# A change to a kernel

A Trainium2 kernel in raw Bass. Each change is traced through the code before it is run; then its result is given, and at the end why.

## The inputs

From the reference program:

~~~python
D_MODEL = 2048
BATCH = 1
SEQ = 256
DEPTH = 1
CHUNK = 64
NORM_EPS = 1e-6
RWKV_HEAD_DIM = 64
RWKV_HEADS = D_MODEL // RWKV_HEAD_DIM
RWKV_DECAY_LORA = 96
RWKV_AAA_LORA = 96
RWKV_GATE_LORA = 256
RWKV_GN_EPS = 64e-5
GDN_HEAD_DIM = 128
GDN_HEADS = D_MODEL // GDN_HEAD_DIM
GDN_CONV = 4
D_FF = -(-8 * D_MODEL // (3 * 256)) * 256
RWKV_SPLITS = (D_MODEL, D_MODEL, D_MODEL, RWKV_DECAY_LORA, RWKV_AAA_LORA, RWKV_GATE_LORA)
RWKV_COLS = sum(RWKV_SPLITS)
IN_SPLITS = (RWKV_COLS, 3 * D_MODEL, D_MODEL, GDN_HEADS, GDN_HEADS, D_MODEL, D_MODEL)
IN_COLS = sum(IN_SPLITS)
kernel_name = 'hybrid_rwkv7_gdn_sandwich_block'
_drawn_inputs = setup_inputs
def setup_inputs(seed: int = 0) -> dict:
    key = jax.random.key(seed)
    ks = jax.random.split(key, 26)
    L, D = DEPTH, D_MODEL
    nrm = lambda kk, shape, s: s * jax.random.normal(kk, shape, jnp.float32)
    gain = lambda kk, shape: 1.0 + nrm(kk, shape, 0.05)
    dt = jnp.exp(jax.random.uniform(ks[21], (L, GDN_HEADS), jnp.float32, math.log(1e-3), math.log(1e-1)))
    return {
        'x': nrm(ks[0], (BATCH, SEQ, D), 1.0),
        'norm_mix_pre': gain(ks[1], (L, D)),
        'norm_mix_post': gain(ks[2], (L, D)),
        'norm_ffn_pre': gain(ks[3], (L, D)),
        'norm_ffn_post': gain(ks[4], (L, D)),
        'w_in': nrm(ks[5], (L, D, IN_COLS), D ** -0.5),
        'rwkv_mix': jax.random.uniform(ks[6], (L, RWKV_COLS), jnp.float32),
        'rwkv_w0': jnp.linspace(-5.0, 1.0, D, dtype=jnp.float32)[None, :] + nrm(ks[7], (L, D), 0.1),
        'rwkv_w2': nrm(ks[8], (L, RWKV_DECAY_LORA, D), 0.1 * RWKV_DECAY_LORA ** -0.5),
        'rwkv_a0': nrm(ks[9], (L, D), 0.1),
        'rwkv_a2': nrm(ks[10], (L, RWKV_AAA_LORA, D), 0.1 * RWKV_AAA_LORA ** -0.5),
        'rwkv_g2': nrm(ks[11], (L, RWKV_GATE_LORA, D), RWKV_GATE_LORA ** -0.5),
        'rwkv_k_k': 0.85 + nrm(ks[12], (L, D), 0.05),
        'rwkv_k_a': gain(ks[13], (L, D)),
        'rwkv_r_k': nrm(ks[14], (L, RWKV_HEADS, RWKV_HEAD_DIM), 0.1),
        'rwkv_ln_w': gain(ks[15], (L, D)),
        'rwkv_ln_b': nrm(ks[16], (L, D), 0.02),
        'gdn_conv_w': nrm(ks[17], (L, GDN_CONV, 3 * D), GDN_CONV ** -0.5),
        'gdn_a_log': jnp.log(jax.random.uniform(ks[18], (L, GDN_HEADS), jnp.float32, 1.0, 16.0)),
        'gdn_dt_bias': dt + jnp.log(-jnp.expm1(-dt)),
        'gdn_norm_w': gain(ks[19], (L, GDN_HEAD_DIM)),
        'w_out': nrm(ks[20], (L, D, D), D ** -0.5),
        'ffn_w_gate': nrm(ks[22], (L, D, D_FF), D ** -0.5),
        'ffn_w_up': nrm(ks[23], (L, D, D_FF), D ** -0.5),
        'ffn_w_down': nrm(ks[24], (L, D_FF, D), D_FF ** -0.5),
    }
def setup_inputs(seed=0):
    import zlib
    import numpy as np
    out = dict(_drawn_inputs(seed))
    spreads = {}
    factors = {'rwkv_w2': 8.0, 'rwkv_k_k': 4.411, 'rwkv_ln_b': 5.102}
    for name, (base, spread) in spreads.items():
        noise = np.random.default_rng([zlib.crc32(name.encode()), seed]).standard_normal(out[name].shape)
        drawn = base * np.exp(spread * noise) if base else spread * noise
        out[name] = jnp.asarray(drawn.astype(out[name].dtype))
    for name, factor in factors.items():
        out[name] = (out[name] * factor).astype(out[name].dtype)
    return out
~~~

## The kernel

This version passes the check below. Parts that the changes do not touch are left out, as marked.

~~~python
from contextlib import ExitStack
import math
import numpy as np
import concourse.bass as bass
from concourse import mybir
F32 = mybir.dt.float32
F32R = mybir.dt.float32r
I32 = mybir.dt.int32
ALU = mybir.AluOpType
ACT = mybir.ActivationFunctionType
AX = mybir.AxisListType
P = 128
D = 2048
T = 256
NT = T // P
KC = D // P
NU = D // P
CH = 64
RH = 64
BK = 32
FF = 5632
FB = FF // 512
FKC = FF // P
LORA_W, LORA_A, LORA_G = 96, 96, 256
COL_LORA = 3 * D
COL_QKV = 3 * D + LORA_W + LORA_A + LORA_G
COL_Z = COL_QKV + 3 * D
COL_BETA = COL_Z + D
COL_GATE = COL_BETA + 32
NORM_EPS = 1e-6
GN_EPS = 64e-5
KAPPA = math.exp(-0.5)
PW = 384
QU = 24
QL = 16
LW = 480
QBUF = 4
LEAD = 2
FIRST = 18
(MIX_R, MIX_K, MIX_V, W0, A0, K_K, K_A, R_K) = range(8)
TAP = (8, 11, 16, 19)
NORM1, NORM2 = 14, 15
OMM, OKA, HW0, HA0 = 22, 25, 26, 27
NPAR = 28
class Steps:
    def __init__(self, sem, names):
        self.sem, self.names, self.n, self.next = sem, list(names), len(names), 0
        assert len(set(names)) == len(names)
    def at(self, name):
        assert self.names[self.next] == name, (name, self.names[self.next])
        self.next = (self.next + 1) % self.n
        return 1
    def after(self, name, unit=0, lag=0):
        return unit * self.n + (self.names.index(name) + 1 - lag * self.n)
    def step(self, name, ins):
        ins.then_inc(self.sem, self.at(name))
def rsqrt_names(tag):
    return [f"{tag}{i}" for i in range(11)]
def rsqrt(nc, dve, done, tag, unit, y, v, t, lag=0):
    names = iter(rsqrt_names(tag))
    def step(ins):
        name = next(names)
        done.step(name, ins)
        dve.wait_ge(done.sem, done.after(name, unit, lag))
    step(nc.vector.tensor_scalar(y.bitcast(I32), v.bitcast(I32), -0.5, 1597463007.0, ALU.mult, ALU.add))
    step(nc.vector.tensor_scalar(v, v, -0.5, None, ALU.mult))
    for _ in range(3):
        step(nc.vector.tensor_tensor(t, y, y, ALU.mult))
        step(nc.vector.tensor_tensor(t, t, v, ALU.mult))
        step(nc.vector.scalar_tensor_tensor(y, t, 1.5, y, ALU.add, ALU.mult))
def build(nc, a, out):
    with ExitStack() as ctx:
        def sb(name, shape, dt=F32, c=ctx):
            return c.enter_context(nc.sbuf_tensor(name, shape, dt))
        def sem(name):
            return ctx.enter_context(nc.semaphore(name))
        ps = ctx.enter_context(nc.psum_tensor("ps", [P, 8, 512], F32))
# ... lines 78 to 90 left out
        hi_ready, lo_ready = sem("hi_ready"), sem("lo_ready")
# ... lines 92 to 97 left out
        def mb(name, shape, dt=F32):
            return sb(name, shape, dt, mix_ctx)
        raw = [mb(f"raw{i}", [P, 8, PW]) for i in range(3)]
        pu = mb("pu", [P, NT, 3 * PW])
        hi = [mb(f"hi{i}", [P, 2, PW], F32R) for i in range(QBUF)]
        lo = [mb(f"lo{i}", [P, 2, PW], F32R) for i in range(QBUF)]
        tlw = mb("tlw", [LORA_W, T])
        tla = mb("tla", [LORA_A, T])
        tlg = mb("tlg", [P, 2, T])
        bg = mb("bg", [P, NT, 2, NU])
        up_masks = mb("up_masks", [P, 2, P])
        strict_up = up_masks[:, 0, :]
        cum_up = up_masks[:, 1, :]
        strict_lo = mb("strict_lo", [P, P])
        fold2 = mb("fold2", [P, 2, CH])
        lev = mb("lev", [P, 5, BK])
        eye = mb("eye", [P, BK])
        ones = mb("ones", [P, 1])
        halves = mb("halves", [P, 1])
        headsel = mb("headsel", [P, 2])
        eps4 = mb("eps4", [P, 4])
        st_scale = mb("st_scale", [P, 6])
        st_eps = mb("st_eps", [P, 6])
        restart = mb("restart", [P, T])
        gnw = mb("gnw", [P, P])
        def columns(j, u):
            if j == 0:
                return [u * P, D + u * P, 2 * D + u * P]
            if j == 1:
                return [COL_QKV + u * P, COL_QKV + D + u * P, COL_QKV + 2 * D + u * P]
            return [COL_Z + u * P, COL_GATE + u * P, COL_GATE + D + u * P]
        def load_unit_weights(sp, u):
            for i in range(6):
                j, half = i // 2, i % 2
                fill = 4 + i
                sp.wait_ge(lo_ready, 24 * u + (4 * fill - 8))
                for seg, col in enumerate(columns(j, u)):
                    sp.dma_start(raw[fill % 3][:, :, seg * P:(seg + 1) * P],
                                 w_in3[:, 8 * half:8 * half + 8, bass.ds(col, P)]
                                 ).then_inc(weights_in[fill % 3], 16)
        def count(u, q):
            return q if u is None else QU * u + (QL + q)
        def raw_quantum(u, q):
            if u is None:
                return raw[(q // 4) % 3][:].rearrange("p a b -> p (a b)")[:, LW * (q % 4):LW * (q % 4) + LW]
            return raw[(q // 4 + 1) % 3][:, 2 * (q % 4):2 * (q % 4) + 2, :]
        def split_of(tiles_, u, q):
            if u is None:
                return tiles_[q % QBUF][:].rearrange("p a b -> p (a b)")[:, 0:LW]
            return tiles_[q % QBUF][:]
        def split_hi(act, u, q):
            fill = q // 4 + (0 if u is None else 4)
            arrived = 48 * (fill // 3 + 1)
            act.wait_ge(weights_in[fill % 3], arrived if u is None else 96 * u + arrived)
            if not (u is None and q < QBUF):
                act.wait_ge(quantum_done, count(u, q + 1 - QBUF))
            nc.scalar.activation(split_of(hi, u, q), raw_quantum(u, q), ACT.Copy).then_inc(hi_ready, 1)
        def split_lo(dve, u, q):
            dve.wait_ge(hi_ready, count(u, q + 1))
            nc.vector.tensor_tensor(split_of(lo, u, q), raw_quantum(u, q),
                                    split_of(hi, u, q).bitcast(F32), ALU.subtract).then_inc(lo_ready, 1)
        def product(o, kc, t, high, low):
            xs = slice(t * P, (t + 1) * P)
            nc.tensor.matmul(o, xh[:, kc, xs], high, start=kc == 0, stop=False)
            nc.tensor.matmul(o, xh[:, kc, xs], low, start=False, stop=False)
            return nc.tensor.matmul(o, xl[:, kc, xs], high, start=False, stop=kc == KC - 1)
        def project(pe, u, q):
            j = q // 8
            if q % 8 == 0 and not (isinstance(u, int) and u + j == 0):
                pe.wait_ge(pass_out, 3 * u + (2 + j))
            pe.wait_ge(lo_ready, count(u, q + 1))
            for k in range(2):
                for t in range(NT):
                    last = product(ps[:, 6 + t, 0:PW], 2 * (q % 8) + k, t, hi[q % QBUF][:, k, :], lo[q % QBUF][:, k, :])
            last.then_inc(quantum_done, 1)
        def project_lora(pe, q):
            pe.wait_ge(lo_ready, count(None, q + 1))
            for t in range(NT):
                last = product(ps[:, 4 + t, 0:LW], q, t, split_of(hi, None, q), split_of(lo, None, q))
            last.then_inc(quantum_done, 1)
        def take_out(act, u, j):
            act.wait_ge(quantum_done, count(u, 8 * (j + 1)))
            for t in range(NT):
                last = nc.scalar.activation(pu[:, t, (j % 3) * PW:(j % 3 + 1) * PW], ps[:, 6 + t, 0:PW], ACT.Copy)
            last.then_inc(pass_out, 1)
        def pass_columns(u, j):
            return 3 * u + (3 + j)
        G8 = range(KC // 2)
        pre_dve = Steps(sem("pre_dve"), ["par", "var0"] + rsqrt_names("rs0_") + ["xs0", "var1"] + rsqrt_names("rs1_") + ["xs1"]
                        + [f"lo{g}" for g in G8]
                        + ["omm", "oka", "hw0", "ha0", "lomm0", "lomm1", "lomm2", "lomm3", "gnw"]
                        + ["shift0", "shift1", "shift2", "shift3", "tlg", "beta", "y", "ymax", "yabs", "sp", "g"])
        pre_act = Steps(sem("pre_act"), ["ss0", "ss1"] + [f"hi{g}" for g in G8]
                        + ["un0", "un1", "un2", "un3", "tlw", "tla", "tlg", "beta", "alog", "exp", "ln"])
        pre_pe = Steps(sem("pre_pe"), ["par"] + [f"x{g}" for g in G8] + ["lora"])
        def transpose_x_pe(pe, done, src, read_out, groups=G8):
            for g in groups:
                if g >= 4:
                    pe.wait_ge(read_out.sem, read_out.after(f"lo{g - 4}"))
                for k in range(2):
                    for t in range(NT):
                        last = nc.tensor.transpose(ps[:, g % 4, k * T + t * P:k * T + (t + 1) * P],
                                                   src[:, t, (2 * g + k) * P:(2 * g + k + 1) * P], ident[:])
                done.step(f"x{g}", last)
        def transpose_x_act(act, done, turned, weight, groups=G8):
            for g in groups:
                act.wait_ge(turned.sem, turned.after(f"x{g}"))
                for k in range(2):
                    kc = 2 * g + k
                    last = nc.scalar.activation(xh[:, kc, :], ps[:, g % 4, k * T:(k + 1) * T], ACT.Copy,
                                                scale=par[:, weight, kc:kc + 1])
                done.step(f"hi{g}", last)
        def transpose_x_dve(dve, done, high, weight, groups=G8):
            for g in groups:
                dve.wait_ge(high.sem, high.after(f"hi{g}"))
                for k in range(2):
                    kc = 2 * g + k
                    last = nc.vector.scalar_tensor_tensor(
                        xl[:, kc, :], ps[:, g % 4, k * T:(k + 1) * T], par[:, weight, kc:kc + 1],
                        xh[:, kc, :].bitcast(F32), ALU.mult, ALU.subtract)
                done.step(f"lo{g}", last)
        w2s = mb("w2s", [LORA_W, P])
        a2s = mb("a2s", [LORA_A, P])
# ... lines 221 to 223 left out
        def load_lora(eng, u):
            eng.dma_start(w2s[:], a["rwkv_w2"][0][:, bass.ds(u * P, P)]).then_inc(lora_in, 16)
            eng.dma_start(a2s[:], a["rwkv_a2"][0][:, bass.ds(u * P, P)]).then_inc(lora_in, 16)
        def load_gate(eng, u):
            g2 = a["rwkv_g2"][0].rearrange("(k p) n -> p k n", p=P)
            eng.dma_start(g2s[:], g2[:, :, bass.ds(u * P, P)]).then_inc(gate_in, 16)
        def load_lnw(eng, u):
            eng.dma_start(lnw[:], a["rwkv_ln_w"][0][bass.ds(u * P, P)].partition_broadcast(P)).then_inc(lnw_in, 16)
        def load_lnb(eng, u):
            eng.dma_start(lnb[:], a["rwkv_ln_b"][0][bass.ds(u * P, P)].partition_broadcast(P)).then_inc(lnb_in, 16)
        N_SMALL = 7
        N_ROWS = 14
        with ExitStack() as c1:
            def tb(name, shape, dt=F32):
                return sb(name, shape, dt, c1)
            xt = tb("xt", [P, NT, D])
            junk = tb("junk", [P, D])
# ... lines 241 to 254 left out
            def rows(v):
                return v.rearrange("(u p) -> u p", p=P)
            mix = a["rwkv_mix"][0]
            with nc.Block() as block:
                @block.sync
                def _(sp):
                    for t in range(NT):
                        sp.dma_start(xt[:, t, :], a["x"][0][t * P:(t + 1) * P, :]).then_inc(x_in[t], 16)
                    for fill in range(4):
                        if fill >= 3:
                            sp.wait_ge(lo_ready, 4 * fill - 8)
                        for at, col, n in ((0, COL_LORA, 224), (224, COL_LORA + 224, 224), (448, COL_BETA, 32)):
                            to = raw[fill % 3][:].rearrange("p a b -> p (a b)")[:, 0:4 * LW]
                            sp.dma_start(to.rearrange("p (k n) -> p k n", k=4)[:, :, at:at + n],
                                         w_in3[:, 4 * fill:4 * fill + 4, col:col + n]
                                         ).then_inc(weights_in[fill % 3], 16)
                    load_unit_weights(sp, 0)
                @block.gpsimd
                def _(pool):
                    made = [0]
                    def chain(ins):
                        made[0] += 1
                        ins.then_inc(masks_made, 1)
                        pool.wait_ge(masks_made, made[0])
                    def keep(tile, pattern, base, cm, op=ALU.is_ge, fill=0.0):
                        chain(nc.gpsimd.affine_select(out=tile, in_=tile, compare_op=op, fill=fill, base=base,
                                                      pattern=pattern, channel_multiplier=cm))
                    def chunks(tile):
                        return tile.rearrange("p (b j) -> p b j", j=CH)
                    chain(nc.gpsimd.memset(ident[:], 0.0))
                    keep(ident[:], [[-1, P]], 0, 1, ALU.not_equal, 1.0)
# ... lines 286 to 293 left out
                    def fold(dst, tile):
                        chain(nc.gpsimd.tensor_tensor(dst, tile[:, 0:BK], tile[:, BK:2 * BK], ALU.add))
                        for q in (2, 3):
                            chain(nc.gpsimd.tensor_tensor(dst, dst, tile[:, BK * q:BK * q + BK], ALU.add))
# ... lines 298 to 303 left out
                        keep(v[:, :, 0, :], [[-2 * m, nb], [0, m]], -m, 1)
                        keep(v[:, :, 0, :], [[2 * m, nb], [0, m]], 2 * m - 1, -1)
                        fold(lev[:, i, :], wide)
                    fold(eye[:], ident)
                    chain(nc.gpsimd.memset(ones[:], 1.0))
                    chain(nc.gpsimd.memset(halves[:], 0.5))
                    chain(nc.gpsimd.memset(headsel[:], 1.0))
                    keep(headsel[:, 0:1], [[0, 1]], RH - 1, -1)
                    keep(headsel[:, 1:2], [[0, 1]], -RH, 1)
                    chain(nc.gpsimd.memset(restart[:], 1.0))
                    chain(nc.gpsimd.memset(restart[:].rearrange("p (c j) -> p c j", j=CH)[:, :, 0:1], 0.0))
                    nc.gpsimd.memset(eps4[:, 0:2], 1e-6)
                    nc.gpsimd.memset(eps4[:, 2:4], 4e-6)
                    nc.gpsimd.memset(st_scale[:, 0:4], 1.0 / RH)
                    nc.gpsimd.memset(st_scale[:, 4:6], 1.0 / P)
                    nc.gpsimd.memset(st_eps[:, 0:4], GN_EPS)
                    nc.gpsimd.memset(st_eps[:, 4:6], NORM_EPS)
                @block.scalar
                def _(act):
                    A, D_, Pe = pre_act, pre_dve, pre_pe
                    vecs = [mix[0:D], mix[D:2 * D], mix[2 * D:3 * D], a["rwkv_w0"][0], a["rwkv_a0"][0],
                            a["rwkv_k_k"][0], a["rwkv_k_a"][0], a["rwkv_r_k"][0].rearrange("h n -> (h n)")]
                    act.dma_start(prow[1][96:112, :], rows(a["norm_mix_pre"][0])).then_inc(rows_in, 16)
                    act.dma_start(prow[1][112:128, :], rows(a["norm_ffn_pre"][0])).then_inc(rows_in, 16)
                    conv = a["gdn_conv_w"][0]
                    for i in range(2):
                        act.dma_start(prow[1][48 * i:48 * i + 48, :], rows(conv[i])).then_inc(rows_in, 16)
                        act.dma_start(prow[2][48 * i:48 * i + 48, :], rows(conv[2 + i])).then_inc(rows_in, 16)
                    for i, v in enumerate(vecs):
                        act.dma_start(prow[0][16 * i:16 * i + 16, :], rows(v)).then_inc(rows_in, 16)
                    for t in range(NT):
                        act.wait_ge(x_in[t], 16)
                        if t:
                            act.wait_ge(A.sem, A.after("ss0"))
                        A.step(f"ss{t}", nc.scalar.activation(junk[:], xt[:, t, :], ACT.Square,
                                                              accum_out=ss[:, t:t + 1]))
                    for q in range(QBUF):
                        split_hi(act, None, q)
                    transpose_x_act(act, A, Pe, NORM1)
                    split_hi(act, None, QBUF)
                    with nc.allow_non_contiguous_dma(reason="a few hundred single values"):
                        for i, (c0, n) in enumerate(lora_cols):
                            act.dma_start(lmix[0:n, i:i + 1],
                                          mix[3 * D + c0:3 * D + c0 + n].rearrange("(p a) -> p a", a=1)
                                          ).then_inc(small_in, 16)
                    act.dma_start(alog[:], a["gdn_a_log"][0].partition_broadcast(P)).then_inc(small_in, 16)
                    act.dma_start(dtb[:], a["gdn_dt_bias"][0].partition_broadcast(P)).then_inc(small_in, 16)
                    act.dma_start(gnw[:], a["gdn_norm_w"][0].partition_broadcast(P)).then_inc(small_in, 16)
                    for q in range(5, QL):
                        split_hi(act, None, q)
                    load_lora(act, 0)
                    load_gate(act, 0)
                    load_lnw(act, 0)
                    load_lnb(act, 0)
                    for q in range(2):
                        split_hi(act, 0, q)
                    act.wait_ge(quantum_done, QL)
                    for t in range(NT):
                        nc.scalar.activation(lp[:, t, :], ps[:, 4 + t, 0:LW], ACT.Copy).then_inc(pass_out, 1)
                    for q in range(2, 6):
                        split_hi(act, 0, q)
                    act.wait_ge(Pe.sem, Pe.after("lora"))
                    act.wait_ge(D_.sem, D_.after("lomm3"))
                    for i, (_, n) in enumerate(lora_cols):
                        A.step(f"un{i}", nc.scalar.activation(
                            lf[0:n, i, :], ps[0:n, i // 2, (i % 2) * T:(i % 2 + 1) * T], ACT.Copy,
                            scale=lomm[0:n, i:i + 1]))
                    split_hi(act, 0, 6)
                    act.wait_ge(D_.sem, D_.after("shift3"))
                    A.step("tlw", nc.scalar.activation(tlw[:], lf[0:LORA_W, 0, :], ACT.Tanh))
                    A.step("tla", nc.scalar.activation(tla[:], lf[0:LORA_A, 1, :], ACT.Copy))
                    A.step("tlg", nc.scalar.activation(tlg[:], lf[:, 2:4, :], ACT.Tanh, scale=0.5))
                    act.wait_ge(pass_out, 2)
                    A.step("beta", nc.scalar.activation(bg[:, :, 0, :], lp[:, :, 448:464], ACT.Tanh, scale=0.5))
                    A.step("alog", nc.scalar.activation(alog[:], alog[:], ACT.Exp))
                    for q in range(7, 10):
                        split_hi(act, 0, q)
                    take_out(act, 0, 0)
                    act.wait_ge(D_.sem, D_.after("yabs"))
                    A.step("exp", nc.scalar.activation(sp1[:], sp1[:], ACT.Exp))
                    act.wait_ge(A.sem, A.after("exp"))
                    A.step("ln", nc.scalar.activation(sp1[:], sp1[:], ACT.Ln, bias=1.0))
                    for q in range(10, FIRST + LEAD):
                        split_hi(act, 0, q)
                        if q == 17:
                            take_out(act, 0, 1)
                @block.vector
                def _(dve):
                    A, D_, Pe = pre_act, pre_dve, pre_pe
                    def step(name, ins):
                        D_.step(name, ins)
                        dve.wait_ge(D_.sem, D_.after(name))
                    dve.wait_ge(Pe.sem, Pe.after("par"))
                    step("par", nc.vector.tensor_copy(par2[:, 0:352], ps[:, 7, 0:352]))
                    for t in range(NT):
# ... lines 399 to 401 left out
                        rsqrt(nc, dve, D_, f"rs{t}_", 0, rx[:, one], ss[:, one], rt[:, one])
                        D_.step(f"xs{t}", nc.vector.tensor_scalar(xt[:, t, :], xt[:, t, :], rx[:, one], None, ALU.mult))
                    split_lo(dve, None, 0)
                    transpose_x_dve(dve, D_, A, NORM1)
                    for q in range(1, 6):
                        split_lo(dve, None, q)
                    for q in (6, 7, 8):
                        split_lo(dve, None, q)
                    for name, src, dst, num, f0, f1 in (("omm", MIX_R, OMM, 3, -1.0, 1.0), ("oka", K_A, OKA, 1, -1.0, 1.0),
                                                        ("hw0", W0, HW0, 1, 0.5, 0.0), ("ha0", A0, HA0, 1, 0.5, 0.0)):
                        step(name, nc.vector.tensor_scalar(par[:, dst:dst + num, :], par[:, src:src + num, :], f0, f1,
                                                           ALU.mult, ALU.add))
                    for q in (9, 10, 11):
                        split_lo(dve, None, q)
                    dve.wait_ge(small_in, 16 * N_SMALL)
                    for i, (_, n) in enumerate(lora_cols):
                        step(f"lomm{i}", nc.vector.tensor_scalar(lomm[0:n, i:i + 1], lmix[0:n, i:i + 1], -1.0, 1.0,
                                                                 ALU.mult, ALU.add))
                    step("gnw", nc.vector.tensor_scalar(gnw[:], gnw[:], 0.25, None, ALU.mult))
                    for q in range(12, QL):
                        split_lo(dve, None, q)
                    for q in range(6):
                        split_lo(dve, 0, q)
# ... lines 425 to 442 left out
                    step("g", nc.vector.scalar_tensor_tensor(
                        bg[:, :, 1, :], sp2[:], -1.0, alog[:].unsqueeze(1).to_broadcast([P, NT, NU]),
                        ALU.mult, ALU.mult))
                    for q in range(11, FIRST + LEAD):
                        split_lo(dve, 0, q)
                @block.tensor
                def _(pe):
# ... lines 450 to 456 left out
                    transpose_x_pe(pe, Pe, xt, D_)
                    for q in range(QL):
                        pe.wait_ge(D_.sem, D_.after(f"lo{q // 2}"))
                        project_lora(pe, q)
                    for q in range(4):
# ... lines 462 to 471 left out
        with ExitStack() as c2:
            def tb(name, shape, dt=F32):
                return sb(name, shape, dt, c2)
            up = tb("up", [P, NPAR])
            ub = tb("ub", [P, NT, 2])
# ... lines 477 to 536 left out
            LV = range(5)
            clear = (sv, xt_)
            QUADS = [slice(BK * q, BK * q + BK) for q in range(P // BK)]
            HALF = [slice(CH * h, CH * h + CH) for h in range(2)]
            CN = range(T // CH)
# ... lines 542 to 563 left out
            E, A, V, G = (Steps(m, names) for m, names in zip(front_sem, (pe_names, act_names, dve_names, pool_names)))
            EB, AB, VB, GB = (Steps(m, names) for m, names in
                              zip(back_sem, (pe_back, act_back, dve_back, ["on", "onw", "ogb"])))
            def wait(eng, steps, name, u, lag=0):
                eng.wait_ge(steps.sem, steps.after(name, u, lag))
            def cols(t):
                return slice(t * P, (t + 1) * P)
            def ccols(c):
                return slice(c * CH, (c + 1) * CH)
            def half(tile, m, odd):
                return tile.rearrange("p a (b e j) -> p a b e j", e=2, j=m)[:, :, :, odd, :]
            def half1(tile, m, odd):
                return tile.rearrange("p (b e j) -> p b e j", e=2, j=m)[:, :, odd, :]
            def mm(o, l, r, start=True, stop=True):
                return nc.tensor.matmul(o, l, r, start=start, stop=stop, skip_group_check=True)
            def chunk_pe(pe, u, lag, k, c):
                def after(steps, name):
                    wait(pe, steps, name, u, lag)
                t, b = c // 2, c % 2
                rb, ro = HALF[b], HALF[1 - b]
                if k == 1:
                    if c == 0:
                        after(A, "xf1")
                        after(V, "tk1")
                        after(G, "uv1")
                    else:
                        after(VB, f"sg{c - 1}")
                    for h, hp in enumerate(HALF):
                        last = mm(ps[hp, 4, 0:CH], sl[:, c, h, 0, :], sv[:, c, h, :])
                    EB.step(f"r{c}", last)
                    if c > 0:
                        after(AB, f"o{c - 1}")
                        mm(ps[ro, 3, 0:P], gq[:, t, 2 if b else 1, :], sg[:], stop=False)
                        EB.step(f"S{c}", mm(ps[rb, 5, 0:P], gq[:, t, 3 if b else 0, :], sg[:]))
                elif k == 2:
                    after(AB, f"r{c}")
# ... lines 600 to 604 left out
                    EB.step(f"u{c}", last)
                    EB.step(f"vn{c}", mm(ps[rb, 5, P:2 * P], xt_[rb, 4 + t, :], rhg[rb, :] if c else vb[rb, 0, :]))
                else:
                    after(AB, f"ub{c}")
                    after(VB, f"vn{c}")
# ... lines 610 to 623 left out
            def gate_pe(pe, u, lag):
                pe.wait_ge(gate_in, 16 * u + (16 - 16 * lag))
                wait(pe, AB, "yb3", u, lag)
                for t in range(NT):
                    for k in range(2):
                        last = mm(ps[:, 5, T + t * P:T + (t + 1) * P], tlg[:, k, cols(t)], g2s[:, k, :], start=k == 0, stop=k == 1)
                EB.step("gate", last)
            def turn_pe(pe, u, lag):
                wait(pe, VB, "mix", u, lag)
                for t in range(NT):
                    last = nc.tensor.transpose(ps[:, 4, cols(t)], yy[:, t, :], ident[:])
                EB.step("mT", last)
            def mix_pe(pe, u, prev, more):
                q_at = [FIRST]
                after_y, after_x = (1, 2, 1, 0, 1), (1, 1, 1, 1, 2)
                def fill(n):
                    for _ in range(n):
                        if more or q_at[0] < QU:
                            project(pe, u, q_at[0])
                            q_at[0] += 1
                def chunk(k, c):
                    if prev:
                        chunk_pe(pe, u, 1, k, c)
                def after(steps, name):
                    wait(pe, steps, name, u)
                pe.wait_ge(pass_out, pass_columns(u, 1))
                if prev:
                    wait(pe, V, "tk1", u, 1)
                for name, todo in (("tr1", ((1, 0, 2 * P), (1, T, PW + 2 * P))), ("tr2", ((0, 0, 0), (0, T, P))),
                                   ("tr3", ((2, 0, PW), (2, T, PW + P)))):
                    if prev and name == "tr3":
                        wait(pe, A, "xf1", u, 1)
# ... lines 656 to 737 left out
                for c in CN:
                    b = c % 2
                    last = mm(ps[HALF[b], 5, (c // 2) * P:(c // 2 + 1) * P], kn[:, ccols(c)],
                              gq[:, c // 2, 3:6:2, :] if b else gq[:, c // 2, 0:5:4, :])
                E.step("g", last)
                fill(2)
                for i in LV:
                    m = 2 << i
                    after(V, f"x{i - 1}" if i else "xi")
                    if i == 0:
                        after(A, "bt")
                    pe.sem_inc(tiles, 1)
                    if i < 4:
                        for p in range(6):
                            for k, q in enumerate(QUADS):
                                last = mm(ps[q, 2, 16 * p:16 * p + 16], tr[q, p, 0, QUADS[k % 2]], half1(xi[q, p, :], m, 0))
                    else:
                        for p in range(6):
                            for even, odd in (QUADS[0:2], QUADS[2:4]):
# ... lines 757 to 759 left out
                    if i < 4:
                        after(V, f"a{i - 1}" if i else "xs")
                        after(V, f"y{i}")
                        pe.sem_inc(tiles, 1)
                        for p in range(6):
                            for q in QUADS:
                                last = mm(ps[q, 2, T + 16 * p:T + 16 * p + 16], xs[q, p, :], yc[q, p, :])
                    else:
                        after(V, "a3")
                        after(A, "yw")
# ... lines 770 to 778 left out
            def finish_pe(pe, u):
                wait(pe, AB, "mT", u, 1)
                for c in CN:
                    for k in (1, 2, 3):
                        chunk_pe(pe, u, 0, k, c)
                gate_pe(pe, u, 0)
                turn_pe(pe, u, 0)
            def chunk_act(act, u, lag, k, c):
                t, b = c // 2, c % 2
                rb, ro = HALF[b], HALF[1 - b]
                def fn(name, o, i, **kw):
                    AB.step(name, nc.scalar.activation(o, i, ACT.Copy, **kw))
# ... lines 791 to 796 left out
                elif k == 2:
                    wait(act, EB, f"u{c}", u, lag)
                    for h, hp in enumerate(HALF):
                        fn(f"u{'ab'[h]}{c}", uv[hp, c, h, :], ps[hp, 4, CH:2 * CH], scale=-1.0)
                else:
                    wait(act, EB, f"y{c}", u, lag)
                    for h, hp in enumerate(HALF):
# ... lines 804 to 806 left out
            def squares_act(act, u, lag):
                wait(act, VB, "yc", u, lag)
                AB.step("ysq", nc.scalar.activation(sqo[:, 0, :], yy[:].rearrange("p a b -> p (a b)"), ACT.Square))
                wait(act, AB, "o3", u, lag)
                AB.step("osq", nc.scalar.activation(sqo[:, 1, :], oo[:].rearrange("p a b -> p (a b)"), ACT.Square))
            def turn_act(act, u, lag):
                wait(act, EB, "mT", u, lag)
                at = bass.ds(u - lag, 1)
                AB.step("mT", nc.scalar.activation(mixT[:, at, :], ps[:, 4:5, 0:T], ACT.Copy))
            def mix_act(act, u, prev, more):
                q_at = [FIRST + LEAD]
                before_y, before_x = (1, 1, 3, 0, 0), (0, 0, 2, 0, 2)
                def fill(n):
                    for _ in range(n):
                        if more or q_at[0] < QU:
                            split_hi(act, u, q_at[0])
                            q_at[0] += 1
                def chunk(k, c):
                    if prev:
                        chunk_act(act, u, 1, k, c)
                def after(steps, name):
                    wait(act, steps, name, u)
                def fn(name, o, i, f=ACT.Copy, **kw):
                    A.step(name, nc.scalar.activation(o, i, f, **kw))
# ... lines 831 to 899 left out
                for t in range(NT):
                    fn(f"vb{t}", vb[:, t, :], ps[:, 4, T + t * P:T + (t + 1) * P], scale=uh[:, t:t + 1])
                fn("gates", thg, pu[:, :, 2 * PW:3 * PW], ACT.Tanh, scale=0.5)
                if prev:
                    wait(act, EB, "gate", u, 1)
# ... lines 905 to 929 left out
                if more:
                    after(G, "bvb")
                    load_lnb(act, u + 1)
                assert not more or q_at[0] == FIRST + QU + LEAD, q_at[0]
            def finish_act(act, u):
                for c in CN:
                    for k in (1, 2, 3):
                        chunk_act(act, u, 0, k, c)
                squares_act(act, u, 0)
                turn_act(act, u, 0)
            def tt_v(steps, name, o, x, y, op=ALU.mult):
                steps.step(name, nc.vector.tensor_tensor(o, x, y, op))
            def ts_v(steps, name, o, x, s1, s2, op0, op1=ALU.bypass):
                if s2 is None:
                    steps.step(name, nc.vector.tensor_scalar(o, x, s1, None, op0))
                else:
                    steps.step(name, nc.vector.tensor_scalar(o, x, s1, s2, op0, op1))
            def stv_v(steps, name, o, x, s, y, op0=ALU.mult, op1=ALU.add):
                steps.step(name, nc.vector.scalar_tensor_tensor(o, x, s, y, op0, op1))
            def chunk_dve(dve, u, lag, k, c):
                t, b = c // 2, c % 2
                rb = HALF[b]
                def after(steps, name):
                    wait(dve, steps, name, u, lag)
# ... lines 954 to 960 left out
                elif c < 3:
# ... lines 962 to 964 left out
                    for h, hp in enumerate(HALF):
                        o = ps[hp, 4, 2 * CH:3 * CH]
                        if c == 0:
                            ts_v(VB, f"s{'ab'[h]}0", sv[hp, 1, h, :], o, wlast[hp, 0:1], None, ALU.mult)
                        else:
                            stv_v(VB, f"s{'ab'[h]}{c}", sv[hp, c + 1, h, :], o, wlast[hp, c:c + 1], stw[hp, :])
# ... lines 971 to 975 left out
                def after(steps, name):
                    wait(dve, steps, name, u, lag)
                def done(name):
                    after(VB, name)
                def tt(*x):
                    tt_v(VB, *x)
# ... lines 982 to 1021 left out
                def fill(n):
                    for _ in range(n):
                        if more or q_at[0] < QU:
                            split_lo(dve, u, q_at[0])
                            q_at[0] += 1
                def chunk(k, c):
                    if prev:
                        chunk_dve(dve, u, 1, k, c)
                def output(part):
                    if prev:
                        output_dve(dve, u, 1, part)
                def after(steps, name):
                    wait(dve, steps, name, u)
                def done(name):
                    after(V, name)
                def tt(*x):
                    tt_v(V, *x)
                def ts(*x):
                    ts_v(V, *x)
                def stv(*x):
                    stv_v(V, *x)
                def shift(i, x, bank, at):
                    stv(f"s{x}", rkv[:, i, 1:T], ps[:, bank, at:at + T - 1], up[:, MIX_R + i:MIX_R + i + 1], rkv[:, i, 1:T])
                def conv(j, i, x, bank, at):
                    d = 3 - j
                    if j:
                        done(f"c{j - 1}{x}")
                    stv(f"c{j}{x}", qkv[:, i, d:T], ps[:, bank, at:at + T - d], up[:, TAP[j] + i:TAP[j] + i + 1], qkv[:, i, d:T])
# ... lines 1050 to 1137 left out
                def masked(name, to, h, rows):
                    tt(name, to, ps[rows, h, :].rearrange("p (c a j) -> p c a j", a=2, j=CH),
                       fold2[rows, :, :].unsqueeze(1).to_broadcast([CH, T // CH, 2, CH]))
# ... lines 1141 to 1163 left out
                    def compact(at):
                        return ps[:, 2, at:at + 6 * 16].rearrange("p (a b j) -> p a b j", a=6, j=m)
# ... lines 1166 to 1186 left out
            def finish_dve(dve, u):
                for c in CN:
                    for k in (1, 2, 3):
                        chunk_dve(dve, u, 0, k, c)
                for part in range(4):
                    output_dve(dve, u, 0, part)
            def tt_g(steps, name, o, x, y, op=ALU.mult):
                steps.step(name, nc.gpsimd.tensor_tensor(o, x, y, op))
            def output_pool(pool, u, lag):
                wait(pool, VB, "r10", u, lag)
                tt_g(GB, "on", oo[:], oo[:], rs[:, 4:6].unsqueeze(2).to_broadcast([P, NT, P]))
                wait(pool, GB, "on", u, lag)
                tt_g(GB, "onw", oo[:], oo[:], gnw[:].unsqueeze(1).to_broadcast([P, NT, P]))
                wait(pool, GB, "onw", u, lag)
                tt_g(GB, "ogb", oo[:], oo[:], gb[:])
            def mix_pool(pool, u, prev):
                def after(steps, name):
                    wait(pool, steps, name, u)
                def tt(*x):
                    tt_g(G, *x)
# ... lines 1207 to 1239 left out
                def _(sp):
                    for u in range(1, NU):
                        load_unit_weights(sp, u)
                @block.gpsimd
                def _(pool):
                    for tile in clear:
                        nc.gpsimd.memset(tile[:], 0.0)
                    mix_pool(pool, 0, False)
                    for u in range(1, NU):
                        mix_pool(pool, u, True)
                    output_pool(pool, NU - 1, 0)
                @block.scalar
                def _(act):
                    mix_act(act, 0, False, True)
                    for u in range(1, NU - 1):
                        mix_act(act, u, True, True)
                    mix_act(act, NU - 1, True, False)
                    finish_act(act, NU - 1)
                @block.vector
                def _(dve):
                    mix_dve(dve, 0, False, True)
                    for u in range(1, NU - 1):
                        mix_dve(dve, u, True, True)
                    mix_dve(dve, NU - 1, True, False)
                    finish_dve(dve, NU - 1)
                @block.tensor
                def _(pe):
                    mix_pe(pe, 0, False, True)
                    for u in range(1, NU - 1):
                        mix_pe(pe, u, True, True)
                    mix_pe(pe, NU - 1, True, False)
                    finish_pe(pe, NU - 1)
        mix_ctx.close()
        CB = 512
        NB = D // CB
# ... lines 1275 to 1284 left out
            def __init__(self, tag):
                self.landed = [sem(f"{tag}_in{i}") for i in range(4)]
                self.hi, self.lo, self.used = sem(f"{tag}_hi"), sem(f"{tag}_lo"), sem(f"{tag}_used")
        def stage_hi(act, s, n, src):
            if not (isinstance(n, int) and n < 2):
                act.wait_ge(s.used, n - 1)
            nc.scalar.activation(whi[s.par][:], src, ACT.Copy).then_inc(s.hi, 1)
            s.par ^= 1
        def stage_lo(dve, s, n, src):
            dve.wait_ge(s.hi, n + 1)
            nc.vector.tensor_tensor(wlo[s.par][:], src, whi[s.par][:].bitcast(F32), ALU.subtract).then_inc(s.lo, 1)
            s.par ^= 1
        def stage_mm(pe, s, n, left_hi, left_lo, o, first, last):
            pe.wait_ge(s.lo, n + 1)
            for k in range(2):
                for t in range(NT):
# ... lines 1301 to 1311 left out
        def post_norm_act(act, A, junk, used, n):
            act.wait_ge(used, n)
            for t in range(NT):
                for b in range(NB):
                    if t + b:
                        act.wait_ge(A.sem, A.after(f"sq{t * NB + b - 1}"))
                    A.step(f"sq{t * NB + b}", nc.scalar.activation(junk, ps[:, 2 * b + t, :], ACT.Square,
                                                                   accum_out=ssy[:, t, b:b + 1]))
        def post_norm_dve(dve, A, V, y, base, dst):
            def done(name):
                dve.wait_ge(V.sem, V.after(name))
# ... lines 1323 to 1336 left out
        with ExitStack() as c3:
# ... lines 1338 to 1340 left out
            S = Stream("out")
            x1_in, row_in = sem("x1_in"), sem("row_in")
            A = Steps(sem("out_act"), ["xh"] + post_act + ["ss0", "ss1", "xs0", "xs1"] + [f"hi{g}" for g in G8])
            V = Steps(sem("out_dve"), ["xl"] + post_dve + ["v2"] + rsqrt_names("q") + [f"lo{g}" for g in G8])
            E = Steps(sem("out_pe"), [f"x{g}" for g in G8])
            w3 = a["w_out"][0].rearrange("(kc p) n -> p kc n", p=P)
            QB = KC // 2
            def quantum(q):
                return wr[:, (q // 2) % 4, 2 * (q % 2):2 * (q % 2) + 2, :]
            with nc.Block() as block:
                @block.sync
                def _(sp):
                    def load(b, i):
                        sp.dma_start(wr[:, i, :, :], w3[:, 4 * i:4 * i + 4, bass.ds(b * CB, CB)]
                                     ).then_inc(S.landed[i], 16)
                    for i in range(4):
                        load(0, i)
                    sp.dma_start(x1[:], a["x"][0].rearrange("(t p) n -> p t n", p=P)).then_inc(x1_in, 16)
                    sp.dma_start(row[:], a["norm_mix_post"][0].partition_broadcast(P)).then_inc(row_in, 16)
                    with sp.Fori(1, NB) as b:
                        for i in range(4):
                            sp.wait_ge(S.lo, b * QB + 2 * i + 2 - QB)
                            load(b, i)
                @block.scalar
# ... lines 1365 to 1367 left out
                    def block_hi(b):
                        for q in range(QB):
                            if q % 2 == 0:
                                act.wait_ge(S.landed[q // 2], b * 16 + 16)
                            stage_hi(act, S, b * QB + q, quantum(q))
# ... lines 1373 to 1392 left out
                    def block_lo(b):
                        for q in range(QB):
                            stage_lo(dve, S, b * QB + q, quantum(q))
# ... lines 1396 to 1406 left out
                def _(pe):
                    S.par = 0
                    pe.wait_ge(V.sem, V.after("xl"))
                    with pe.Fori(0, NB) as b:
                        for q in range(QB):
                            stage_mm(pe, S, b * QB + q, xh[:, 2 * q:2 * q + 2, :], xl[:, 2 * q:2 * q + 2, :],
                                     lambda t: ps[:, bass.ds(b * NT + t, 1), :], q == 0, q == QB - 1)
                    pe.wait_ge(A.sem, A.after("xs1"))
                    transpose_x_pe(pe, E, y1, V)
# ... lines 1416 to 1422 left out
        S = Stream("ffn")
# ... lines 1424 to 1428 left out
        A = Steps(sem("ffn_act"), post_act)
        V = Steps(sem("ffn_dve"), post_dve)
# ... lines 1431 to 1433 left out
        QF = 2 * (KC // 2)
        QD = QF * FB
        JD = FKC // 2
        def quantum(q):
            return wr[:, (q // 2) % 4, 2 * (q % 2):2 * (q % 2) + 2, :]
        def down_quantum(s, b):
            return wr[:, 2 * s:2 * s + 2, :, :].rearrange("p k a c -> p k (a c)")[:, :, b * CB:(b + 1) * CB]
        with nc.Block() as block:
            @block.sync
            def _(sp):
                def load(jb, f, first):
                    if not (first and f < 4):
                        sp.wait_ge(S.lo, jb * QF + 2 * f - 6)
                    w = wg if f < 4 else wu
                    kc = 4 * (f % 4)
                    sp.dma_start(wr[:, f % 4, :, :], w[:, kc:kc + 4, bass.ds(jb * CB, CB)]
                                 ).then_inc(S.landed[f % 4], 16)
# ... lines 1451 to 1456 left out
                def load_down(j, s, split):
                    sp.wait_ge(S.lo, split)
                    src = wd[j] if isinstance(j, int) else wd[bass.ds(j, 1)].rearrange("o p k n -> p (o k) n")
                    sp.dma_start(wr[:, 2 * s:2 * s + 2, :, :].rearrange("p k a c -> p k (a c)"), src
                                 ).then_inc(down_in[s], 16)
# ... lines 1462 to 1472 left out
                def store(jb):
                    act.wait_ge(turned, jb + 1)
                    nc.scalar.activation(hidT[:, bass.ds(jb * 4, 4), :],
                                         ps[:, 4:6, :].rearrange("p a (k c) -> p (a k) c", c=T), ACT.Copy
                                         ).then_inc(stored, 1)
                def block_act(jb, first):
                    for q in range(QF):
                        if q % 2 == 0:
                            act.wait_ge(S.landed[(q // 2) % 4], jb * 32 + 16 * (q // 8 + 1))
                        stage_hi(act, S, jb * QF + q, quantum(q))
                        if q == 3 and not first:
                            store(jb - 1)
                        if q == 9:
                            act.wait_ge(S.used, jb * QF + QF // 2)
                            nc.scalar.activation(tg_[:], ps[:, 0:2, :], ACT.Tanh, scale=0.5).then_inc(tanh_done, 1)
# ... lines 1488 to 1491 left out
                def down_act(j, s, n, landed):
                    if not isinstance(j, int):
                        act.wait_ge(S.used, n - NB)
                    nc.scalar.activation(hh[s][:], hidT[:, bass.ds(j * 2, 2), :], ACT.Copy).then_inc(left_hi, 1)
                    act.wait_ge(down_in[s], landed)
                    for b in range(NB):
                        stage_hi(act, S, n + b, down_quantum(s, b))
# ... lines 1499 to 1508 left out
                def hidden(jb):
                    dve.wait_ge(S.used, jb * QF + QF)
                    nc.vector.scalar_tensor_tensor(hid[:], gg[:], 0.5, ps[:, 2:4, :], ALU.mult, ALU.mult
                                                   ).then_inc(hidden_done, 1)
                def block_dve(jb, first):
                    for q in range(QF):
                        stage_lo(dve, S, jb * QF + q, quantum(q))
                        if q == 1 and not first:
                            dve.wait_ge(gate_done, jb)
                            hidden(jb - 1)
                        if q == 9:
                            dve.wait_ge(tanh_done, jb + 1)
                            nc.vector.scalar_tensor_tensor(gg[:], tg_[:], 1.0, ps[:, 0:2, :], ALU.add, ALU.mult
                                                           ).then_inc(gate_done, 1)
# ... lines 1523 to 1527 left out
                def down_dve(j, s, n):
                    dve.wait_ge(left_hi, j + 1)
                    nc.vector.tensor_tensor(hl[s][:], hidT[:, bass.ds(j * 2, 2), :], hh[s][:].bitcast(F32),
                                            ALU.subtract).then_inc(left_lo, 1)
                    for b in range(NB):
                        stage_lo(dve, S, n + b, down_quantum(s, b))
# ... lines 1534 to 1543 left out
                def turn(jb):
                    pe.wait_ge(hidden_done, jb + 1)
                    for k in range(4):
                        for t in range(NT):
                            c0 = (k % 2) * T + t * P
                            last = nc.tensor.transpose(ps[:, 4 + k // 2, c0:c0 + P], hid[:, t, k * P:(k + 1) * P],
                                                       ident[:])
                    last.then_inc(turned, 1)
                def block_pe(jb, first):
                    for q in range(QF):
                        g = q // (QF // 2)
                        if q == 0 and not first:
                            pe.wait_ge(gate_done, jb)
                        if q == 2 and not first:
                            turn(jb - 1)
                        kc = 2 * (q % (QF // 2))
                        stage_mm(pe, S, jb * QF + q, xh[:, kc:kc + 2, :], xl[:, kc:kc + 2, :],
                                 lambda t: ps[:, 2 * g + t, :], kc == 0, kc == KC - 2)
# ... lines 1562 to 1566 left out
                def down_pe(j, s, n, first, last):
                    pe.wait_ge(left_lo, j + 1)
                    for b in range(NB):
                        stage_mm(pe, S, n + b, hh[s][:], hl[s][:], lambda t: ps[:, 2 * b + t, :], first, last)
# ... lines 1571 to 1575 left out
_INS = ["x", "norm_mix_pre", "norm_mix_post", "norm_ffn_pre", "norm_ffn_post", "w_in", "rwkv_mix", "rwkv_w0",
        "rwkv_w2", "rwkv_a0", "rwkv_a2", "rwkv_g2", "rwkv_k_k", "rwkv_k_a", "rwkv_r_k", "rwkv_ln_w", "rwkv_ln_b",
        "gdn_conv_w", "gdn_a_log", "gdn_dt_bias", "gdn_norm_w", "w_out", "ffn_w_gate", "ffn_w_up", "ffn_w_down"]
def kernel(**inputs):
# ... lines 1580 to 1583 left out
    for name in _INS:
        v = np.ascontiguousarray(inputs[name])
        arrays[f"in_{name}"] = v
        aps[name] = nc.dram_tensor(f"in_{name}", v.shape, mybir.dt.from_np(v.dtype), kind="ExternalInput").ap()
    out = nc.dram_tensor("out_x", (1, T, D), F32, kind="ExternalOutput").ap()
# ... lines 1589 to 1592 left out
~~~

## The check

Each version is built for the chip and then run in the instruction-level simulator with its race detector on. The run must end, and the outputs must be finite and agree with the reference within bounds. A version can fail by a data race, a semaphore race, a deadlock, NaN or inf, wrong values, a read of memory that it has not written, or a refusal by the build. The simulator fills memory that was never written with NaN and refuses most reads of bytes that still belong to an earlier tile.

## Change 1, to the kernel above

~~~diff
--- before.py
+++ after.py
@@ -34,8 +34,8 @@
 QU = 24
 QL = 16
 LW = 480
-QBUF = 4
-LEAD = 2
+QBUF = 6
+LEAD = 3
 FIRST = 18
 (MIX_R, MIX_K, MIX_V, W0, A0, K_K, K_A, R_K) = range(8)
 TAP = (8, 11, 16, 19)
@@ -141,10 +141,12 @@
             if u is None:
                 return raw[(q // 4) % 3][:].rearrange("p a b -> p (a b)")[:, LW * (q % 4):LW * (q % 4) + LW]
             return raw[(q // 4 + 1) % 3][:, 2 * (q % 4):2 * (q % 4) + 2, :]
+        def held(u, q):
+            return (q if u is None else QL + q) % QBUF
         def split_of(tiles_, u, q):
             if u is None:
-                return tiles_[q % QBUF][:].rearrange("p a b -> p (a b)")[:, 0:LW]
-            return tiles_[q % QBUF][:]
+                return tiles_[held(u, q)][:].rearrange("p a b -> p (a b)")[:, 0:LW]
+            return tiles_[held(u, q)][:]
         def split_hi(act, u, q):
             fill = q // 4 + (0 if u is None else 4)
             arrived = 48 * (fill // 3 + 1)
@@ -168,7 +170,7 @@
             pe.wait_ge(lo_ready, count(u, q + 1))
             for k in range(2):
                 for t in range(NT):
-                    last = product(ps[:, 6 + t, 0:PW], 2 * (q % 8) + k, t, hi[q % QBUF][:, k, :], lo[q % QBUF][:, k, :])
+                    last = product(ps[:, 6 + t, 0:PW], 2 * (q % 8) + k, t, hi[held(u, q)][:, k, :], lo[held(u, q)][:, k, :])
             last.then_inc(quantum_done, 1)
         def project_lora(pe, q):
             pe.wait_ge(lo_ready, count(None, q + 1))
@@ -337,10 +339,10 @@
                             act.wait_ge(A.sem, A.after("ss0"))
                         A.step(f"ss{t}", nc.scalar.activation(junk[:], xt[:, t, :], ACT.Square,
                                                               accum_out=ss[:, t:t + 1]))
-                    for q in range(QBUF):
+                    for q in range(4):
                         split_hi(act, None, q)
                     transpose_x_act(act, A, Pe, NORM1)
-                    split_hi(act, None, QBUF)
+                    split_hi(act, None, 4)
                     with nc.allow_non_contiguous_dma(reason="a few hundred single values"):
                         for i, (c0, n) in enumerate(lora_cols):
                             act.dma_start(lmix[0:n, i:i + 1],
~~~

### Trace

1. Hunks, in the diff's order.
   - Constants: QBUF goes from 4 to 6 and LEAD from 2 to 3. QBUF sizes `hi` and `lo` and sets the distance in the `quantum_done` wait. LEAD sets how far ACT and DVE run ahead of PE.
   - `held(u, q)` is new: q modulo 6 for the lora quanta, (16 + q) modulo 6 for unit quanta. `split_of` uses it.
   - `project` indexes `hi` and `lo` through `held`.
   - ACT in the first block: `range(QBUF)` becomes `range(4)`, and `split_hi(act, None, QBUF)` becomes `split_hi(act, None, 4)`.

2. Slot numbering. The global number of a quantum is q for lora and 24u + 16 + q for a unit, as `count` gives it. `held` leaves out 24u, and 24 mod 6 = 0, so the slot is the global number mod 6.
   - Lora q=15: slot 3. Unit 0 q=0: global 16, slot 4. Unit 0 q=23: global 39, slot 3. Unit 1 q=0: global 40, slot 4.
   - The fill loops let q run past 24 with the same u. u=0, q=24 gives 40 mod 6 = 4, the same as u=1, q=0.
   - The old `q % QBUF` would have put unit 0 q=0 in slot 0, not 4; with QBUF=4 the 16 vanished. ACT (`split_of(hi…)`), DVE (`split_of(lo…)`, `split_of(hi…)`) and PE (`hi[held(u, q)]`) now agree. `project_lora` also goes through `split_of`.

3. Can ACT overwrite a slot still being read? The guard is `act.wait_ge(quantum_done, count(u, q + 1 - QBUF))`.
   - Lora q=0..5 take slots 0..5 for the first time, with no wait: correct.
   - Lora q=6 waits for 1: quantum 0, the previous holder of slot 0, is done.
   - Unit 0 q=0 waits for 16 - 5 = 11: global 10 is finished, and 10 mod 6 = 4.
   - Unit 5 q=30 waits for 120 + 16 + 25 = 161: the quantum is global 166, the old holder is 160, and 161 increments cover 0..160.
   
   `last.then_inc(quantum_done, 1)` sits on the last matmul. The Trainium skill's TensorE page says matmuls start and complete in program order, so that increment covers all matmuls of the quantum.

4. Is the subtraction's read of `hi`, or its write of `lo`, uncovered? PE does quantum g after `lo_ready` ≥ g+1, so `quantum_done` for g implies that DVE has read `hi` of g. DVE writes `lo` of g after `hi_ready` ≥ g+1, and ACT made that `hi` only after `quantum_done` ≥ g-5. Hence the old `lo` was consumed. Two hops of semaphores order it.

5. Removed waits. Lora q=4 used to wait for `quantum_done` ≥ 1 and q=5 for ≥ 2; both waits vanish. What follows q=4 on ACT: DMAs into `lmix`, `alog`, `dtb`, `gnw`. Did they need PE's first quantum? In the printed code PE's lora quanta read only `xh`, `xl`, `hi`, `lo` and write PSUM banks 4 and 5; none of these is a DMA target. `raw[1]` for q=4 is guarded by `weights_in[1]` ≥ 48, which its three DMAs give. PE keeps its own gates on `xh` and `xl` (`D_.after(f"lo{q // 2}")`). No order is lost there.

6. Raw buffers with the longer lead. In the first block ACT and DVE now go to q=20 (`range(10, FIRST + LEAD)` and `range(11, FIRST + LEAD)`).
   - q=20 lies in fill 5 + 4 = 9, raw[0]. ACT waits for weights_in[0] ≥ 48 · 4 = 192.
   - Loads into raw[0] are fills 0, 3, 6 and 9, three DMAs of 16 each: 192. Fill 9 is i=5 of `load_unit_weights(sp, 0)`, in this same block, and waits for `lo_ready` ≥ 28, which is quantum 27; DVE makes that without needing fill 9.
   - Before the change the last split was q=19, in fill 8. So fill 9 is now consumed within the block, and its load is also issued within it.
   - Within a unit, q=44 (the largest, 18 + 24 + 3 - 1) is fill 15, raw[0]: 96u + 288. Fills 0, 3, 6, 9, 12, 15 are six loads at u=0: 288. Fills 12 and 15 belong to unit 1 and are i=2 and i=5, which sync issues in the second block once `lo_ready` has advanced; fill 15 waits for 24 + 28 = 52, while q=44 is global 60.
   
   Fill n+3 is issued only after all four `lo` of fill n, so two fills never share a count in flight.

7. Deadlock at the end of the first block. ACT: split 17 waits for 28, take_out(0, 1) waits for 16 + 16 = 32, then splits 18, 19 and 20 wait for 29, 30 and 31. PE reaches 32 with q=15, whose `hi` precedes. take_out(0, 0) comes after split 9 and needs 24, quantum q=7: its `hi` is already issued. PE's q=16 waits for `pass_out` 4: two from lp, one each from the two take_outs. Part of PE's and DVE's lists is left out, but these waits do not tighten.

8. Deadlock in the unit loop. At fill slot s ACT splits q = s+21 and waits for quantum s+15, PE's slot s-3. Before, q = s+20 waited for s+16, slot s-2. PE at slot s projects s+18, whose split is ACT's slot s-3, formerly s-2. Both edges became looser by one slot. DVE follows ACT at the same slot if it starts at FIRST + LEAD; its start line is left out. take_out positions in mix_act are left out too, but each edge into them only loosens.
   - Counts: ACT's printed assert `q_at[0] == FIRST + QU + LEAD` demands 24 fills, independent of LEAD.
   - Last unit, more False: ACT fills 21, 22, 23 and stops; PE fills 18..23. All 24 quanta are made and consumed.

9. Early splits against raw reuse: does ACT need a fill whose load waits on a DVE step further on? Quantum g in fill f needs `lo` through 4f - 9, at most g-9, which is nine slots back on DVE. ACT is never asked for a value ahead of itself.

10. Space. Each buffer is 2 · 384 · 4 = 3072 B; four more add 12288 B per partition.
    - Printed mix_ctx tiles: raw 36864, pu 9216, hi and lo 36864, the small ones about 9 KB, and w2s, a2s with the left-out g2s, lnw, lnb about 3 KB: near 95 KB.
    - xh, xl and presumably mixT take about 16 KB each, so around 146 KB before the inner contexts. The first context adds xt 16384, junk 8192, lp, lf and prow, to around 181 KB, under the roughly 208 KiB the Trainium skill gives as usable.
    - The second context's tile list is left out, so its total cannot be formed; about 66 KB remain for it. `mix_ctx.close()` precedes the later phases, so they do not grow.

11. Operand legality: the new tiles have the old shape and F32R dtype. Lora views take 480 of 768 elements, inside the tile. PSUM banks 4 to 7 are used as before. Other uses of `hi` and `lo` do not appear in the printed lines.

12. Weighing. The riskiest new access is ACT's write of unit 0 q=0 into slot 4 at the lora-to-unit seam. It is closed by the wait for 11 together with `(q if u is None else QL + q) % QBUF`. The new early consumption of fill 9 closes on the count of 192. What stays open is the unprinted second-context space and the DVE's unprinted start; no printed line shows a fault. The version is expected to pass.

Verdict before the run: it passes the check (chance of passing: 88 in 100).

### Result

The version passed the check. It also gave the right result on a Trainium2 chip.

## Why change 1 passed

A near version failed with a data race:

~~~text
RaceCondition: Single-core race (core 0)
WRITE(hi5) without proper synchronization with prior op READ(hi5) which is DVE instruction #49, but this WRITE is only synchronized with DVE instructions through #36.
Prior Instruction I-500 : DVE TensorTensor wait:S[hi_ready]>=6 out=[dt.float32r@lo5_set:[[768, 128], [1, 480]]] in=[dt.float32@raw1_set+480:[[3072, 128], [1, 480]], dt.float32@hi5_set:[[768, 128], [1, 480]]] op=AluOpType.subtract  update:S[lo_ready]++1
Current Instruction I-283 : ACT Activation wait:S[weights_in1]>=48 out=[dt.float32r@hi5_set:[[768, 128], [1, 480]]] in=[dt.float32@raw1_set+480:[[3072, 128], [1, 480]], 0, 1, 0] func=ActivationFunctionType.Copy  update:S[hi_ready]++1
~~~

From that version to this one:

~~~diff
--- before.py
+++ after.py
@@ -340,8 +340,8 @@
                         A.step(f"ss{t}", nc.scalar.activation(junk[:], xt[:, t, :], ACT.Square,
                                                               accum_out=ss[:, t:t + 1]))
-                    for q in range(QBUF):
+                    for q in range(4):
                         split_hi(act, None, q)
                     transpose_x_act(act, A, Pe, NORM1)
-                    split_hi(act, None, QBUF)
+                    split_hi(act, None, 4)
                     with nc.allow_non_contiguous_dma(reason="a few hundred single values"):
                         for i, (c0, n) in enumerate(lora_cols):
~~~

The easiest place to break was the first block of ACT, where the lora quanta are split in three separate pieces: a loop, one call, then `range(5, QL)`. That last start is a literal. With `range(4)` and `split_hi(act, None, 4)` the pieces give 0..3, 4 and 5..15: sixteen splits, each once.

The near version kept `range(QBUF)` and `split_hi(act, None, QBUF)` with QBUF at 6. It therefore split 0..5, then 6, then 5 and 6 again. The second split of q=5 carries no `quantum_done` wait, because `not (u is None and q < QBUF)` is false, so only `weights_in` holds it. That is I-283: an ACT write of `hi5` with `wait:S[weights_in1]>=48`. I-500 is the DVE subtraction of q=5 (`hi_ready` >= 6), which still reads `hi5`; nothing makes ACT wait for it. In the kernel before the change QBUF was 4, so the same lines gave 0..3 and 4, and joined `range(5, QL)` exactly.

The deciding rule comes from the code and is confirmed by the message: the skipped wait is sound only for the first use of a slot. Later reuse is held by `count(u, q + 1 - QBUF)` with slots numbered by `held`, where 24 mod 6 = 0.

The trace in hindsight. The forecast was right. Steps 2 and 3 decided it: the slot is the global number mod 6, and the wait covers the holder six back (11 for unit 0 q=0, 161 for global 166). One check is missing: step 3 takes 0..5 as first uses and step 5 looks at the removed waits, but neither tallies 0..3, 4 and 5..15 to show each quantum split once, the property the near version lost. Steps 8 and 10 rested on left-out lines: DVE's start in the unit loop, the take_out positions, and the second context's tiles. The pass settles those doubts for this build and for the chip run.

To carry over. When a buffer-depth constant changes, list the indices that every loop and single call using it produces, beside neighbouring loops with literal bounds, and check that each quantum is issued exactly once, above all where the code skips the wait for the first uses of a slot.
